# A change to a kernel

A Trainium2 kernel in raw Bass. Each change is traced through the code before it is run; then its result is given, and at the end why.

## The inputs

From the reference program:

~~~python
D_MODEL = 1024
BATCH = 1
SEQ = 128
DEPTH = 2
DEC_BATCH = 1
DEC_SEQ = 512
PAST_LEN = 128
GRID_W = 64
MLA_HEADS = 8
Q_LORA = 384
KV_LORA = 256
QK_NOPE = 64
QK_ROPE = 32
V_HEAD = 64
MLA_W = MLA_HEADS * V_HEAD
SOFTMAX_SCALE = (QK_NOPE + QK_ROPE) ** -0.5
ROPE_BASE = 10000.0
Q_BLOCK = 128
CONV_W = 256
CONV_K = 31
GMLP_W = 256
GMLP_GROUPS = 4
GMLP_CHUNK = 128
POOL_W = 256
POOL_WINDOWS = (2, 4, 8, 16)
POOL_GROUPS = 4
N_BRANCH = 4
D_FF = 2816
FFN_K = 3
NORM_EPS = 1e-6
OFF_KV = Q_LORA
OFF_CONV = OFF_KV + KV_LORA + QK_ROPE
OFF_GMLP = OFF_CONV + 2 * CONV_W
OFF_POOL = OFF_GMLP + 2 * GMLP_W
OFF_GATE = OFF_POOL + POOL_W
D_IN = OFF_GATE + N_BRANCH * D_MODEL
kernel_name = "hybrid_diffusion_parallel_mla_conv_gmlp_pool_step"
~~~

The reference program's inputs, by name, type and shape:

~~~text
x_prompt: float32 [1, 128, 1024]
x_sample: float32 [1, 512, 1024]
cache_ckv: float32 [1, 2, 128, 256]
cache_kpe: float32 [1, 2, 128, 32]
c: float32 [1, 1024]
c_ctx: float32 [1024]
ada_w: float32 [2, 1024, 6144]
ada_b: float32 [2, 6144]
pre_mix_g: float32 [2, 1024]
post_mix_g: float32 [2, 1024]
pre_ffn_g: float32 [2, 1024]
post_ffn_g: float32 [2, 1024]
w_in: float32 [2, 1024, 6048]
b_gate: float32 [2, 4096]
q_norm_g: float32 [2, 384]
w_q_b: float32 [2, 384, 768]
kv_norm_g: float32 [2, 256]
w_kv_b: float32 [2, 256, 1024]
w_o_mla: float32 [2, 512, 1024]
conv_dw: float32 [2, 31, 256]
conv_dw_b: float32 [2, 256]
conv_ln_g: float32 [2, 256]
conv_ln_b: float32 [2, 256]
w_conv_out: float32 [2, 256, 1024]
gmlp_ln_g: float32 [2, 256]
gmlp_ln_b: float32 [2, 256]
gmlp_ws: float32 [2, 4, 128, 128]
gmlp_bs: float32 [2, 4, 128]
w_gmlp_out: float32 [2, 256, 1024]
pool_w: float32 [2, 4, 64, 64]
pool_scale: float32 [2, 256]
w_pool_out: float32 [2, 256, 1024]
w_out: float32 [2, 1024, 1024]
ffn_up: float32 [2, 1024, 5632]
ffn_dw: float32 [2, 3, 5632]
ffn_dw_b: float32 [2, 5632]
ffn_down: float32 [2, 2816, 1024]
~~~

## The kernel

This version passes the check below. Parts that the changes do not touch are left out, as marked.

~~~python
from contextlib import ExitStack
import numpy as np
import concourse.bass as bass
from concourse import mybir
from concourse.alu_op_type import AluOpType as ALU
F32 = mybir.dt.float32
F32R = mybir.dt.float32r
I32 = mybir.dt.int32
ACT = mybir.ActivationFunctionType
AX = mybir.AxisListType
P = 128
DEPTH = 2
D_MODEL = 1024
DC = D_MODEL // P
SEQ, DEC_SEQ, PAST = 128, 512, 128
# ... lines 16 to 24 left out
HALO = CONV_K // 2
D_FF = 2816
FFC = D_FF // P
# ... lines 28 to 36 left out
CONV_TOK = SEQ + 2 + DEC_SEQ + 2
HALF = TOK // 2
REGIONS = ((0, SEQ, 0), (SAMPLE0, DEC_SEQ, 1))
NBLK = 5
# ... lines 41 to 63 left out
ADA_MIX, ADA_G = 2 * DC, DC
# ... lines 65 to 100 left out
BRANCH_CHUNKS = ((0, 4), (6, 2), (8, 2), (4, 2))
# ... lines 102 to 109 left out
PARAMS = (("pre_mix_g", DC), ("post_mix_g", DC), ("pre_ffn_g", DC), ("post_ffn_g", DC), ("q_norm_g", QC), ("kv_norm_g", KVC),
          ("b_gate", 4 * DC), ("conv_dw", 2 * CONV_K), ("conv_dw_b", 2), ("conv_ln_g", 2), ("conv_ln_b", 2), ("pool_scale", 2),
          ("ffn_dw", 3 * 2 * FFC), ("ffn_dw_b", 2 * FFC), ("ada_b", 48))
PCOL, NPARAM = {}, 0
for _name, _n in PARAMS:
    PCOL[_name] = NPARAM
# ... lines 116 to 118 left out
EDGE = 8
# ... lines 120 to 124 left out
def trunk_kernel(nc, x_in, cond_in, w_ada, w_lin, w_merge, w_pair, params_in, tables_in, ctx_ckv, ctx_kpe, const_in,
                 y_out, ckv_out, kpe_out):
    with ExitStack() as ctx:
        end = [16512]
        def sb(name, words, dt=F32, at=None, shape=None):
            offset = end[0] if at is None else at
            if at is None:
# ... lines 132 to 146 left out
        par = sb("par", NPARAM)
# ... lines 148 to 225 left out
        up_x = u("up_x", 0, 4 * 648, shape=[4, 648])
        up_y = u("up_y", E0, 4 * CONV_TOK, shape=[4, CONV_TOK])
        up_t = u("up_t", 4 * 648, 2 * CONV_TOK, shape=[2, CONV_TOK])
# ... lines 229 to 250 left out
            return ps[lo:hi, 2 * s + g, 0:(SEQ, DEC_SEQ)[g]]
        def two(ap):
            return ap.rearrange("p (a b) -> p a b", a=2)
        def sem(name):
            return ctx.enter_context(nc.semaphore(name))
        const_in_place = sem("const_in_place")
        x_loaded = sem("x_loaded")
        raw_loaded = [sem(f"raw_loaded{s}") for s in range(SLOTS)]
        raw_empty = [sem(f"raw_empty{s}") for s in range(SLOTS)]
        w_split = [sem(f"w_split{s}") for s in range(SLOTS)]
        w_used = [sem(f"w_used{s}") for s in range(SLOTS)]
        set_full = [sem(f"set_full{s}") for s in range(4)]
        set_empty = [sem(f"set_empty{s}") for s in range(4)]
        layer_free = sem("layer_free")
        par_loaded = sem("par_loaded")
        ws_loaded = sem("ws_loaded")
        ada_loaded = sem("ada_loaded")
        ada_pre_loaded = [sem(f"ada_pre_loaded{i}") for i in range(ADA_LOADS)]
        ada_pre_summed = sem("ada_pre_summed")
        inv_ready = sem("inv_ready")
        ada_summed = sem("ada_summed")
        mod_ready = sem("mod_ready")
        conv1_done = sem("conv1_done")
        ctx_loaded = sem("ctx_loaded")
        pw_loaded = sem("pw_loaded")
        pw_used = sem("pw_used")
        cond_tanh = sem("cond_tanh")
        cond_ready = sem("cond_ready")
        sum_ready = sem("sum_ready")
        diag_ready = sem("diag_ready")
        x_new = sem("x_new")
        x_summed = sem("x_summed")
        par_free = sem("par_free")
        tables_loaded = sem("tables_loaded")
        gain_ready = sem("gain_ready")
        yb_ready = sem("yb_ready")
        sq2_ready = sem("sq2_ready")
        sq2_used = sem("sq2_used")
        sq_ready = sem("sq_ready")
        sq_used = sem("sq_used")
        t_ready = sem("t_ready")
        hi_ready = sem("hi_ready")
        h_ready = sem("h_ready")
        p1_copied = sem("p1_copied")
        gmlp_in = sem("gmlp_in")
        gmlp_norm = sem("gmlp_norm")
        pool_x_free = sem("pool_x_free")
        pool_ready = sem("pool_ready")
        conv_in = sem("conv_in")
        conv_done = sem("conv_done")
        conv_norm = sem("conv_norm")
        conv_pre = sem("conv_pre")
        conv_silu = sem("conv_silu")
        qkv_ready = sem("qkv_ready")
        qkv_out = sem("qkv_out")
        q_part = sem("q_part")
        q_sum = sem("q_sum")
        q_hi_ready = sem("q_hi_ready")
        q_ready = sem("q_ready")
        k_ready = sem("k_ready")
        attn_ready = sem("attn_ready")
        sums_ready = sem("sums_ready")
        br_part = sem("br_part")
        br_ready = sem("br_ready")
        gate_ready = sem("gate_ready")
        merge_sum = sem("merge_sum")
        mg_part = sem("mg_part")
# ... lines 318 to 323 stand in the diff
        a_ready = sem("a_ready")
        pool_steps = sem("pool_steps")
        y_stored = sem("y_stored")
        def ring_round(L, phase, k):
            return L * RING_LAYER + (RING0[phase] + k)
        def set_use(L, phase, s, k):
            return L * SET_LAYER[s] + (SET_PRE[s] + SET0[phase][s] + k)
        def attn_use(L, item, k=0):
            s, n = ATTN_USE[item]
            return set_use(L, "attn", s, n + k)
        def ada_trio(L, k):
            return L * 2 * ADA_TRIOS + k
        def late_trio(L, k):
            return L * 2 * ADA_TRIOS + (ADA_TRIOS + k)
        def pre_tiles(i):
            t = range(i * ADA_MIX // ADA_LOADS, (i + 1) * ADA_MIX // ADA_LOADS)
            return t[0::2], t[1::2]
        def mods(L, k):
            return L * 2 * ADA_TRIOS + (1 + k)
        block = ctx.enter_context(nc.Block())
        @block.sync
        def _(sp):
            sp.dma_start(const[:, :], const_in).then_inc(const_in_place, 16)
            sp.dma_start(cond[:, :, :], cond_in).then_inc(const_in_place, 16)
            def load_linear(L, phase, first_round, rounds):
                with sp.Fori(0, rounds) as r:
                    for s in range(SLOTS):
                        sp.wait_ge(raw_empty[s], ring_round(L, phase, first_round + 1) + r)
                        src = w_lin[bass.ds(L * LIN_BLOCKS + r * SLOTS + (LIN0[phase] + first_round * SLOTS + s), 1)]
                        sp.dma_start(w_raw[:, s, :], src.rearrange("a p n -> (a p) n")).then_inc(raw_loaded[s], 16)
            with sp.Fori(0, DEPTH) as L:
                sp.wait_ge(par_free, L + 1)
                sp.dma_start(par[:, :], params_in[bass.ds(L, 1)].rearrange("a p n -> (a p) n")).then_inc(par_loaded, 16)
                load_linear(L, "p1", 0, 1)
                sp.wait_ge(ada_pre_loaded[1], 16)
                sp.wait_ge(layer_free, L + 1)
                sp.dma_start(tables[:, :], tables_in[bass.ds(L, 1), :, 0:1024].rearrange("a p n -> (a p) n")).then_inc(tables_loaded, 16)
                load_linear(L, "p1", 1, 1)
                sp.wait_ge(h_ready, L * 2 * DC + DC)
                sp.dma_start(ckv[:, :, DEC_SEQ:KEYS], ctx_ckv[bass.ds(L, 1)].rearrange("a p c n -> (a p) c n")).then_inc(ctx_loaded, 16)
                sp.dma_start(kpe[:, DEC_SEQ:KEYS], ctx_kpe[bass.ds(L, 1)].rearrange("a p n -> (a p) n")).then_inc(ctx_loaded, 16)
                sp.dma_start(ws_t[:, :], tables_in[bass.ds(L, 1), :, 1024:1536].rearrange("a p n -> (a p) n")).then_inc(ws_loaded, 16)
                load_linear(L, "p1", 2, P1_BLOCKS // SLOTS - 2)
                for p in range(N_PAIRS):
                    sp.wait_ge(pw_used, L * N_PAIRS + (p + 1))
                    sp.dma_start(pw[:, :], w_pair[bass.ds(L * N_PAIRS + p, 1)].rearrange("a p n -> (a p) n")).then_inc(pw_loaded, 16)
                with sp.Fori(0, DC) as d:
                    at = 0
                    for b, n in enumerate(MERGE_SIZES):
                        s, k = b % SLOTS, b // SLOTS
                        sp.wait_ge(raw_empty[s], ring_round(L, "merge", k + 1) + d * MERGE_ROUNDS)
                        src = w_merge[bass.ds(L * DC + d, 1), :, at * P:(at + n) * P]
                        sp.dma_start(w_raw[:, s, 0:n * P], src.rearrange("a p n -> (a p) n")).then_inc(raw_loaded[s], 16)
                        at += n
                load_linear(L, "out", 0, OUT_BLOCKS // SLOTS)
                load_linear(L, "up", 0, UP_BLOCKS // SLOTS)
                load_linear(L, "down", 0, DOWN_BLOCKS // SLOTS)
            for c in range(DC):
                sp.wait_ge(x_new, c + 1)
                sp.dma_start(y_out[c], x[:, c, :]).then_inc(y_stored, 16)
            sp.wait_ge(y_stored, 16 * DC)
        @block.gpsimd
        def _(pool):
            for s in range(SLOTS):
                pool.sem_inc(raw_empty[s], 1)
            pool.sem_inc(pw_used, 1)
            def split(L, phase, r, nth, s, n, step=None):
# ... lines 391 to 395 left out
                pool.tensor_scalar(w_hi[:, s, 0:n * P], raw, 1.0, 0.0, ALU.mult, ALU.add)
# ... lines 397 to 403 left out
            def split_linear(L, phase, rounds, first=0):
                with pool.Fori(0, rounds - first) as r:
                    for s in range(SLOTS):
                        split(L, phase, r, first, s, TILES)
            for s in range(SLOTS):
                pool.sem_inc(w_used[s], 1)
            with pool.Fori(0, DEPTH) as L:
# ... lines 411 to 415 left out
                for k in range(CONV_K):
                    dst = conv_tmp[:, 0:CLEN] if k else conv_acc[:, 0, 0:CLEN]
                    pool.tensor_scalar(dst, conv_x[:, 0, k:k + CLEN], par[:, PCOL["conv_dw"] + k:PCOL["conv_dw"] + k + 1],
                                       0.0 if k else par[:, PCOL["conv_dw_b"]:PCOL["conv_dw_b"] + 1], ALU.mult, ALU.add)
                    pool.drain()
                    if k:
                        pool.tensor_tensor(conv_acc[:, 0, 0:CLEN], conv_acc[:, 0, 0:CLEN], dst, ALU.add)
# ... lines 423 to 425 left out
                for k in range(CONV_1, CONV_K):
                    pool.tensor_scalar(conv_tmp[:, 0:CLEN], conv_x[:, 1, k:k + CLEN],
                                       par[:, PCOL["conv_dw"] + CONV_K + k:PCOL["conv_dw"] + CONV_K + k + 1], 0.0, ALU.mult, ALU.add)
                    pool.drain()
                    pool.tensor_tensor(conv_acc[:, 1, 0:CLEN], conv_acc[:, 1, 0:CLEN], conv_tmp[:, 0:CLEN], ALU.add)
# ... lines 431 to 439 left out
        def _(pe):
# ... lines 441 to 490 left out
            def ada(n, s):
                pe.wait_ge(ada_summed, n)
                for t in range(ADA_TRIO):
                    for g in range(2):
                        at = HALF + 2 * t + g
                        pe.matmul(ps[:, 2 * s, at:at + 1], ada_part[:, g, t, :], ones[:, 0:1], start=True, stop=True)
# ... lines 497 to 511 left out
            def output_sums(L, phase, n_sum, n_diag, xy, sq2, src):
# ... lines 513 to 515 left out
                for i, part in enumerate((xy, sq2)):
                    for b in range(NBLK):
                        at = NBLK * i + b
                        last = pe.matmul(ps[:, 6, at:at + 1], part[:, BLOCK_COL[b]:BLOCK_COL[b] + P], ones[:, 0:1], start=True, stop=True)
# ... lines 520 to 541 left out
            with pe.Fori(0, DEPTH) as L:
# ... lines 543 to 643 left out
                def shift_rows(h):
                    s = opened(("t", h))
                    taken(("m", h, 3))
                    for j in range(NBLK):
                        bank, at = (0, j * P) if j < 4 else (1, 0)
                        last = pe.matmul(ps[0:QK + 1, 2 * s + bank, at:at + P], neg_max[:, j:j + QK + 1], ident_r[:, :], start=True, stop=True)
# ... lines 650 to 668 left out
                def weighted(h, b):
# ... lines 670 to 679 left out
                    at = (b % 2) * DEC_SEQ
                    if b < 5:
                        pe.matmul(ps[:, 2 * s, :], vals, probs_t[b // 2 % 2][:, at:at + DEC_SEQ], start=(b == 0), stop=(b == 4))
                    else:
                        pe.matmul(ps[:, 2 * s + 1, 0:SEQ], vals, probs_t[0][:, at:at + SEQ], start=True, stop=True).then_inc(set_full[s], 1)
# ... lines 685 to 691 left out
                def conv_to_tokens(k, blocks):
                    s = opened(("c", k))
                    for i, b in enumerate(blocks):
                        at = 0 if b == 0 else SEQ + HALO + (b - 1) * P
                        for c in range(2):
                            last = pe.transpose(ps[:, 2 * s + i // 2, (i % 2) * 256 + c * P:(i % 2) * 256 + (c + 1) * P],
                                                conv_acc[:, c, at:at + P], ident)
# ... lines 699 to 746 left out
                with pe.Fori(0, DC) as d:
                    b0 = gate = 0
                    for s, half, branch in MERGE_PLAN:
# ... lines 750 to 758 left out
                        else:
                            first, n = BRANCH_CHUNKS[branch]
                            pe.wait_ge(br_ready, L * 10 + BRANCH_SPLIT[branch])
                            rhs = lambda k, first=first: (br_hi[:, first + k, :], br_lo[:, first + k, :])
# ... lines 763 to 805 left out
                def last_chunks(q, first):
                    end = (q + 1) * FFC - 1
                    for s in range(4):
                        for n in range(first, end + 1):
# ... lines 810 to 836 left out
        def _(ac):
            def full(L, phase, s, k):
                ac.wait_ge(set_full[s], set_use(L, phase, s, k + 1))
            def square(dst, src, L, n, first, i=0):
                ac.wait_ge(sq_used, L * SQ_LAYER + (n + (1 if first else 0)) + i)
# ... lines 842 to 845 left out
            def chunk(t, k):
                return t[:, bass.ds(k, 1), :].rearrange("p a b -> p (a b)")
# ... lines 848 to 854 left out
            def next_h(L, phase, k, n, n_inv, hx, inv):
                keep_inv_rms(L, phase, 1, k, n_inv, inv)
                for c in range(DC):
                    ac.wait_ge(t_ready, n * DC + (c + 1))
                    for c0, m, g in REGIONS:
                        last = ac.activation(h_hi[:, c, c0:c0 + m], hx[:, c % 2, c0:c0 + m], ACT.Identity, bias=mod_b[:, c, g:g + 1])
                    last.then_inc(hi_ready, 1)
            def output_tile(s, c, L, n, first=False):
                ac.activation(yb[:, c, 0:SAMPLE0], ps[:, 2 * s, 0:SAMPLE0], ACT.Copy, scale=mod_g[:, c, 0:1])
                ac.activation(yb[:, c, SAMPLE0:HALF], ps[:, 2 * s, SAMPLE0:HALF], ACT.Copy, scale=mod_g[:, c, 1:2])
                ac.activation(yb[:, c, HALF:TOK], ps[:, 2 * s + 1, 0:HALF], ACT.Copy, scale=mod_g[:, c, 1:2]).then_inc(yb_ready, 1)
                square(two(sq[:, s % 2, :]), halves(s), L, n, first)
# ... lines 867 to 875 left out
            ac.activation(cond_t[:, :, :], cond[:, :, :], ACT.Tanh, scale=0.5).then_inc(cond_tanh, 1)
            def load_ada(L, n, i=0):
                row = L * (2 * ADA) + (ADA_MIX + n * ADA_TRIO) + i * ADA_TRIO
                ac.dma_start(ada_raw[:, :, :], w_ada[bass.ds(row, ADA_TRIO)].rearrange("a p n -> p a n")).then_inc(ada_loaded, 16)
            def keep_ada(s, dst, t=0, n=ADA_TRIO):
                at = HALF + 2 * t
                return ac.activation(dst.rearrange("p a b -> p (a b)"), ps[:, 2 * s, at:at + 2 * n], ACT.Copy)
# ... lines 883 to 895 left out
            with ac.Fori(0, DEPTH) as L:
# ... lines 897 to 927 left out
                for c in range(2):
                    s = tile_done(10 + 3 * c)
                    ac.activation(two(br[:, 2 + c, :]), halves(s), ACT.Tanh, scale=0.5).then_inc(set_empty[s], 1)
# ... lines 931 to 943 left out
                ac.dma_start(ckv_out[bass.ds(L, 1)].rearrange("a p c n -> (a p) c n"), ckv[:, :, KEYS:NKEY]).then_inc(qkv_out, 16)
                ac.dma_start(kpe_out[bass.ds(L, 1)].rearrange("a p n -> (a p) n"), kpe[:, KEYS:NKEY]).then_inc(qkv_out, 16)
# ... lines 946 to 976 left out
                def exponential(h, i):
                    s = attn_full(("s", h, i))
                    n = (1024, 1024, KEYS)[i]
                    ac.activation(probs_t[i % 2][:, 0:n], line(s, n), ACT.Exp, scale=SOFTMAX_SCALE).then_inc(set_empty[s], 1)
# ... lines 981 to 985 left out
                def pool_scaled(c):
                    s = attn_full(("pool", c))
                    ac.activation(two(br[:, 8 + c, :]), halves(s), ACT.Copy, scale=par[:, PCOL["pool_scale"] + c:PCOL["pool_scale"] + c + 1])\
# ... lines 989 to 1016 left out
                def convolution_branch():
                    for c in range(2):
                        full(L, "lnback", 2 + c, 0)
                        for c0, m, g in REGIONS:
                            last = ac.activation(br[:, 4 + c, c0:c0 + m], region(2 + c, g), ACT.Identity,
                                                 scale=par[:, PCOL["conv_ln_g"] + c:PCOL["conv_ln_g"] + c + 1],
                                                 bias=par[:, PCOL["conv_ln_b"] + c:PCOL["conv_ln_b"] + c + 1])
                        last.then_inc(set_empty[2 + c], 1)
                        ac.wait_ge(set_empty[2 + c], set_use(L, "lnback", 2 + c, 2))
                        for c0, m, g in REGIONS:
                            last = ac.activation(hx[:, c, c0:c0 + m], br[:, 4 + c, c0:c0 + m], ACT.Tanh, scale=0.5)
                        last.then_inc(conv_pre, 1)
                convolution_branch()
                ac.wait_ge(attn_ready, (L + 1) * HEADS + 1)
                ac.wait_ge(qkv_out, (L + 1) * 32)
                for n, c in enumerate(SPLIT_ORDER):
                    if n == BRANCH_SPLIT[2]:
                        ac.wait_ge(conv_silu, (L + 1) * 2)
                        load_ada(L, 0)
                    ac.activation(br_hi[:, c, :], br[:, c, :], ACT.Copy).then_inc(br_part, 1)
                ac.wait_ge(br_ready, (L + 1) * 10)
                def merge_step(d):
                    for b, (s, k) in enumerate((s, k) for s, k, branch in MERGE_PLAN if branch is None):
                        ac.wait_ge(set_full[s], set_use(L, "merge", s, k + 1) + d * 2)
                        ac.sem_inc(w_used[GATE_LAST_SLOT[b]], 1)
                        if b == 3:
                            load_ada(L, 1, d)
                            keep_ada(s, mod[:, bass.ds(d * ADA_TRIO + ADA, ADA_TRIO), :]).then_inc(mod_ready, 1)
                        if b == 0:
                            ac.wait_ge(merge_sum, (L * DC + d) + 1)
                        elif b >= 2:
                            ac.wait_ge(set_empty[b], set_use(L, "merge", b, 1) + d * 2 + 1)
                        ac.activation(two(gate_t[:, b % 2, :]), halves(s), ACT.Tanh, scale=0.5, bias=half_gate[:, bass.ds(d + BRANCHES[b] * DC, 1)])\
                            .then_inc(gate_ready, 1)
                        ac.wait_ge(gate_ready, (L * DC + d) * 4 + (b + 1))
                        ac.sem_inc(set_empty[s], 1)
                    ac.wait_ge(merge_sum, (L * DC + d) + 2)
                    dst = mg_hi[:, d, :] if isinstance(d, int) else chunk(mg_hi, d)
                    ac.activation(dst, macc[:, :], ACT.Copy, scale=0.5).then_inc(mg_part, 1)
                with ac.Fori(0, DC) as d:
                    merge_step(d)
                ac.wait_ge(mg_ready, (L + 1) * DC)
                ac.wait_ge(gain_ready, 2 * L + 1)
                for i in range(2):
                    for j in range(4):
                        full(L, "out", j, i)
                        if j == 3:
                            ac.sem_inc(w_used[SLOTS - 1], 1)
                        if i == 1 and j == 0:
                            load_ada(L, ADA_TRIOS + 1)
                            keep_ada(j, mod[:, FFC:ADA, :], 0, 2)
                            keep_ada(j, mod[:, 2:3, :], 2, 1).then_inc(mod_ready, 1)
                        c = 4 * i + j
                        output_tile(j, c, L, SQ_OUT + c)
                        square_of_scaled(c, out_sq2, L * 2 * DC + c)
                keep_inv_rms(L, "gap2", 2, 0, L * NINV + 3, inv_rms)
                next_h(L, "gap2", 1, L * 2 + 1, L * NINV + 4, hx_up, inv_up)
                def up_step(i, first=False, last=False, keep=None, row=None, trio=None, ada_set=0):
                    for j in range(4):
                        q = j // 2
                        if last and j == 3:
                            hi_part(0, 0)
                            hi_part(1, 1)
                        ac.wait_ge(set_full[j], set_use(L, "up", j, 1) + i)
                        if last and j == 3:
                            ac.sem_inc(w_used[SLOTS - 1], 1)
                        if j == ada_set and keep is not None:
                            if keep == "rows":
                                load_ada(L, ADA_TRIOS + trio[0] + 1, trio[1])
                                keep_ada(j, mod[:, bass.ds(row, ADA_TRIO), :]).then_inc(mod_ready, 1)
                            else:
                                keep_ada(j, mod[:, FFC - 1:FFC, :], 0, 1)
                                keep_ada(j, mod[:, 0:2, :], 1, 2).then_inc(mod_ready, 1)
                        if j % 2 == 0:
                            ac.wait_ge(up_conv, L * FFC + (q + 1) + i * 2)
                        s0 = 2 + SEQ + 2
                        ac.activation(up_x[:, j, 2:2 + SEQ], ps[:, 2 * j, 0:SEQ], ACT.Copy)
                        ac.activation(up_x[:, j, s0:s0 + HALF - SAMPLE0], ps[:, 2 * j, SAMPLE0:HALF], ACT.Copy)
# ... lines 1095 to 1100 stand in the diff
                            ac.wait_ge(up_conv, L * FFC + (q + 3) + i * 2)
                            ac.activation(up_t[:, q, :], up_y[:, 2 * q, :], ACT.Tanh, scale=0.5).then_inc(up_tanh, 1)
                def hi_part(n, k, i=0):
                    if isinstance(i, int) and n in (FFC + 2, FFC + 3, 2 * FFC - 1):
                        ac.wait_ge(w_used[(n - 4) % SLOTS], ring_round(L, "down", (n - 4) // SLOTS + 2))
                    elif n >= 2 and n not in (FFC, FFC + 1, 2 * FFC - 3, 2 * FFC - 2):
                        ac.wait_ge(w_used[(n - 2) % SLOTS], ring_round(L, "down", (n - 2) // SLOTS + 2) + i)
                    if n < FFC:
                        ac.wait_ge(act_ready, L * FFC + (n + 1) + i * SLOTS)
                    src = act[:, k, :] if isinstance(k, int) else chunk(act, k)
                    ac.activation(a_part_of(n, True), src, ACT.Copy).then_inc(a_part, 1)
                up_step(0, first=True)
                with ac.Fori(0, 3) as r:
                    up_step(r * 3 + 1, keep="rows", row=r * (2 * ADA_TRIO) + ADA_TRIO, trio=(1, r * 2), ada_set=1)
                    up_step(r * 3 + 2, keep="rows", row=r * (2 * ADA_TRIO) + 2 * ADA_TRIO, trio=(2, r * 2), ada_set=3)
                    up_step(r * 3 + 3)
                up_step(FFC // 2 - 1, last=True, keep="last", ada_set=1)
                def outputs(q):
                    for s in range(4):
                        full(L, "down", s, q)
                        if s == 3:
                            ac.sem_inc(w_used[((q + 1) * FFC - 1) % SLOTS], 1)
                        output_tile(s, 4 * q + s, L, SQ_DOWN + 4 * q + s, q == 0 and s == 0)
                        if q == 1:
                            square_of_scaled(DC // 2 + s, down_sq2, L * 2 * DC + DC + DC // 2 + s)
                for k in range(3, 2 + SLOTS):
                    hi_part(k, k)
                with ac.Fori(1, (FFC - 2) // SLOTS) as i:
                    for k in range(2, 2 + SLOTS):
                        hi_part(k, i * SLOTS + k, i)
                hi_part(FFC, 0)
                hi_part(FFC + 1, 1)
                ac.wait_ge(gain_ready, 2 * L + 2)
                outputs(0)
                for k in range(2, 2 + SLOTS):
                    hi_part(FFC + k, k)
                    square_of_scaled(k - 2, down_sq2, L * 2 * DC + DC + k - 2)
                with ac.Fori(1, (FFC - 2) // SLOTS - 1) as i:
                    for k in range(2, 2 + SLOTS):
                        hi_part(FFC + k, i * SLOTS + k, i)
                for n in range(FFC + LAST4, 2 * FFC):
                    hi_part(n, n - FFC)
                outputs(1)
                ac.sem_inc(layer_free, 1)
                keep_inv_rms(L, "tail", 2, 0, L * NINV + 5, inv_rms)
        @block.vector
        def _(dv):
            def full(L, phase, s, k):
                dv.wait_ge(set_full[s], set_use(L, phase, s, k + 1))
            def chunk(t, k):
                return t[:, bass.ds(k, 1), :].rearrange("p a b -> p (a b)")
            def add_square(sums, b, L, n, i=0):
                dv.wait_ge(sq_ready, L * SQ_LAYER + (n + 1) + i)
                dv.tensor_tensor(sums[:, :], sums[:, :], sq[:, b, :], ALU.add).then_inc(sq_used, 1)
                dv.drain()
            def inverse_root(src, scale):
                dv.tensor_scalar(var_e, src, scale, EPS, ALU.mult, ALU.add)
                dv.drain()
                dv.tensor_scalar(rstd.bitcast(I32), var_e.bitcast(I32), -0.5, 1597463007.0, ALU.mult, ALU.add)
                dv.drain()
                for _ in range(3):
                    dv.tensor_tensor(nw_a, rstd, rstd, ALU.mult)
                    dv.drain()
                    dv.scalar_tensor_tensor(out=nw_b, in0=nw_a, scalar=-0.5, in1=var_e, op0=ALU.mult, op1=ALU.mult)
                    dv.drain()
                    dv.scalar_tensor_tensor(out=rstd, in0=nw_b, scalar=1.5, in1=rstd, op0=ALU.add, op1=ALU.mult)
                    dv.drain()
# ... lines 1168 to 1175 left out
            def output_norms(L, phase, dst, dst_next):
# ... lines 1177 to 1180 left out
                dv.scalar_tensor_tensor(out=nw_b, in0=ps[:, 6, 0:NBLK], scalar=2.0, in1=nw_a, op0=ALU.mult, op1=ALU.add)
# ... lines 1182 to 1185 left out
                dv.tensor_tensor(x_sq, x_sq, nw_a, ALU.add)
# ... lines 1187 to 1198 left out
            def add_products(c, L, n, xy, xy_sum, sq2, sq2_sum):
                dv.tensor_tensor(xy_sum[:, :], xy_sum[:, :], xy[:, :], ALU.add)
                dv.wait_ge(sq2_ready, n + 1)
                dv.tensor_tensor(sq2_sum[:, :], sq2_sum[:, :], sq2[:, c % 2, :], ALU.add).then_inc(sq2_used, 1)
                dv.drain()
            def sum_tiles(raw, acc, signal):
                n = raw.shape[1]
                for k in range(DC):
                    for g in range(2):
# ... lines 1208 to 1210 left out
                        else:
                            last = dv.scalar_tensor_tensor(out=acc[:, g, 0:n, :], in0=w, scalar=cond[:, k, g:g + 1],
                                                           in1=acc[:, g, 0:n, :], op0=ALU.mult, op1=ALU.add)
# ... lines 1214 to 1219 left out
            def output_gain(tile, ada_tile, post_g):
                bias = par[:, PCOL["ada_b"] + ada_tile:PCOL["ada_b"] + ada_tile + ADA_G, None].broadcast_to([P, ADA_G, 2])
                dv.tensor_tensor(mod[:, tile:tile + ADA_G, :], mod[:, tile:tile + ADA_G, :], bias, ALU.add)
                dv.drain()
                g = par[:, PCOL[post_g]:PCOL[post_g] + DC, None].broadcast_to([P, DC, 2])
                dv.tensor_tensor(mod_g[:, :, :], mod[:, tile:tile + ADA_G, :], g, ALU.mult)
                dv.drain()
            def update_x(c):
                dv.tensor_tensor(yb[:, c, :], yb[:, c, :], inv_rms[:, :], ALU.mult)
                dv.drain()
                return dv.tensor_tensor(x[:, c, :], x[:, c, :], yb[:, c, :], ALU.add)
            def next_mod(L, n_mod, tile, ada_tile, pre_g):
                dv.wait_ge(mod_ready, n_mod)
                m = mod[:, tile:tile + ADA_MIX, :]
                bias = par[:, PCOL["ada_b"] + ada_tile:PCOL["ada_b"] + ada_tile + ADA_MIX, None].broadcast_to([P, ADA_MIX, 2])
                dv.tensor_tensor(m, m, bias, ALU.add)
                dv.drain()
                g = par[:, PCOL[pre_g]:PCOL[pre_g] + DC, None].broadcast_to([P, DC, 2])
                dv.scalar_tensor_tensor(out=mod_a[:, :, :], in0=mod[:, tile + DC:tile + 2 * DC, :], scalar=1.0, in1=g, op0=ALU.add, op1=ALU.mult)
                dv.tensor_copy(mod_b[:, :, :], mod[:, tile:tile + DC, :])
                dv.drain()
            def next_h(L, n, n_inv, hx, inv):
# ... lines 1242 to 1247 left out
                for c in range(DC + 1):
# ... lines 1249 to 1256 left out
                    if c >= 1:
                        dv.wait_ge(hi_ready, n * DC + c)
                        for c0, m, g in REGIONS:
                            last = dv.scalar_tensor_tensor(out=h_lo[:, c - 1, c0:c0 + m], in0=hx[:, (c - 1) % 2, c0:c0 + m],
                                                           scalar=mod_b[:, c - 1, g:g + 1], in1=h_hi[:, c - 1, c0:c0 + m],
                                                           op0=ALU.add, op1=ALU.subtract)
# ... lines 1263 to 1279 left out
            def rotate(dst, pe_rows, swapped_rows):
# ... lines 1281 to 1283 left out
                return dv.tensor_tensor(dst, hx[64:96, 0, 0:DEC_SEQ], hx[64:96, 1, 0:DEC_SEQ], ALU.add)
# ... lines 1285 to 1293 left out
            dv.tensor_scalar(cond_t[:, :, :], cond_t[:, :, :], 0.5, 0.5, ALU.mult, ALU.add)
# ... lines 1295 to 1313 left out
            with dv.Fori(0, DEPTH) as L:
                dv.wait_ge(par_loaded, (L + 1) * 16)
                dv.tensor_scalar(half_gate[:, :], par[:, PCOL["b_gate"]:PCOL["b_gate"] + 4 * DC], 0.5, None, ALU.mult)
# ... lines 1317 to 1337 left out
                for c in range(QC):
                    for c0, m, g in REGIONS:
                        dv.scalar_tensor_tensor(out=qa[:, c, c0:c0 + m], in0=qa[:, c, c0:c0 + m], scalar=par[:, PCOL["q_norm_g"] + c:PCOL["q_norm_g"] + c + 1],
# ... lines 1341 to 1344 left out
                for c in range(KVC):
                    for c0, m, g in REGIONS:
                        to = 0 if g else KEYS
                        dv.scalar_tensor_tensor(out=ckv[:, c, to:to + m], in0=kv_raw[:, c, c0:c0 + m], scalar=par[:, PCOL["kv_norm_g"] + c:PCOL["kv_norm_g"] + c + 1],
# ... lines 1349 to 1360 left out
                def gated_input(c):
                    dv.wait_ge(p1_copied, L * 10 + (7 + 2 * c))
                    dv.tensor_scalar(br[:, 2 + c, :], br[:, 2 + c, :], 0.5, 0.5, ALU.mult, ALU.add)
# ... lines 1364 to 1368 left out
                def pool_sums(c):
                    dv.wait_ge(p1_copied, L * 10 + (8 + 2 * c))
                    n = PPAD
                    dv.tensor_tensor(sum_a[:, 1:n], pool_x[:, 0:n - 1], pool_x[:, 1:n], ALU.add)
                    dv.drain()
                    dv.tensor_tensor(sum_b[:, 2:n - 1], sum_a[:, 1:n - 2], sum_a[:, 3:n], ALU.add)
                    dv.drain()
                def pool_wide_sums():
                    n = PPAD
                    dv.tensor_tensor(sum_a[:, 4:n - 3], sum_b[:, 2:n - 5], sum_b[:, 6:n - 1], ALU.add)
                    dv.drain()
                    dv.tensor_tensor(sum_b[:, 8:n - 7], sum_a[:, 4:n - 11], sum_a[:, 12:n - 3], ALU.add)
                    dv.drain()
                def pool_means(c):
# ... lines 1383 to 1385 left out
                    for g, m in enumerate((SEQ, DEC_SEQ)):
                        p0 = EDGE + (SEQ + EDGE) * g
                        for side in range(2):
                            at = p0 + side * (m - EDGE)
                            dv.tensor_tensor(sum_a[:, at:at + EDGE], sum_a[:, at:at + EDGE], edge[:, c, side, :], ALU.mult)
# ... lines 1391 to 1409 left out
                for i, op in enumerate((ALU.mult, ALU.add)):
# ... lines 1411 to 1416 left out
                for c in range(2):
                    full(L, "p1", c, 5)
                    t = tables[:, 512 + c * P:512 + (c + 1) * P]
                    dv.tensor_tensor(hx[:, c, 0:SEQ], region(c, 0), t, ALU.add)
                    dv.tensor_tensor(hx[:, c, SAMPLE0:SAMPLE0 + DEC_SEQ].rearrange("p (a b) -> p a b", a=4),
                                     region(c, 1).rearrange("p (a b) -> p a b", a=4), t[:, None, :].broadcast_to([P, 4, P]), ALU.add)
# ... lines 1423 to 1428 left out
                tap1 = PCOL["conv_dw"] + CONV_K
                dv.tensor_scalar(conv_acc[:, 1, 0:CLEN], conv_x[:, 1, 0:CLEN], par[:, tap1:tap1 + 1],
                                 par[:, PCOL["conv_dw_b"] + 1:PCOL["conv_dw_b"] + 2], ALU.mult, ALU.add)
# ... lines 1432 to 1438 left out
                def rotated(h):
# ... lines 1440 to 1449 left out
                    dv.tensor_tensor(hx[64:96, 0, 0:DEC_SEQ], hx[64:96, 0, 0:DEC_SEQ], hx[64:96, 1, 0:DEC_SEQ], ALU.add).then_inc(q_sum, 1)
# ... lines 1451 to 1480 left out
                def taps(first, n):
                    for k in range(first, first + n):
                        dv.scalar_tensor_tensor(out=conv_acc[:, 1, 0:CLEN], in0=conv_x[:, 1, k:k + CLEN], scalar=par[:, tap1 + k:tap1 + k + 1],
                                                in1=conv_acc[:, 1, 0:CLEN], op0=ALU.mult, op1=ALU.add)
# ... lines 1485 to 1508 left out
                    if h % 2 == 1:
                        keys_rest(h // 2 + 1)
                    for j in range(4):
                        row_max(h + 1, j)
                        if h == 2:
                            taps(7 + j, 1)
                head_out(HEADS - 2)
                s, _ = ATTN_USE[("c", 1)]
                dv.wait_ge(set_empty[s], attn_use(L, ("c", 1), 2))
                def conv_src(b):
                    return conv_tok[:, b, :]
                statistics(conv_src)
                moments()
                standardise(conv_tok, conv_src)
                dv.sem_inc(conv_norm, 1)
                head_out(HEADS - 1)
                for n, c in enumerate(SPLIT_ORDER):
                    if n == BRANCH_SPLIT[2]:
                        for b in range(2):
                            dv.wait_ge(conv_pre, L * 2 + (b + 1))
                            for c0, m, g in REGIONS:
                                dv.tensor_scalar(hx[:, b, c0:c0 + m], hx[:, b, c0:c0 + m], 0.5, 0.5, ALU.mult, ALU.add)
                            dv.drain()
                            for c0, m, g in REGIONS:
                                last = dv.tensor_tensor(br[:, 4 + b, c0:c0 + m], br[:, 4 + b, c0:c0 + m], hx[:, b, c0:c0 + m], ALU.mult)
                            last.then_inc(conv_silu, 1)
                        dv.drain()
                    dv.wait_ge(br_part, L * 10 + (n + 1))
                    dv.tensor_tensor(br_lo[:, c, :], br[:, c, :], br_hi[:, c, :], ALU.subtract).then_inc(br_ready, 1)
                def merge_step(d):
                    for b, (s, k) in enumerate((s, k) for s, k, branch in MERGE_PLAN if branch is not None):
                        if b == 1:
                            ada(ada_trio(L, 1) + d)
                        dv.wait_ge(set_full[s], set_use(L, "merge", s, k + 1) + d * 2)
                        dv.sem_inc(w_used[BRANCH_LAST_SLOT[b]], 1)
                        dv.wait_ge(gate_ready, (L * DC + d) * 4 + (b + 1))
                        dst = macc if b == 0 else mtmp
                        dv.scalar_tensor_tensor(out=two(dst[:, :]), in0=two(gate_t[:, b % 2, :]), scalar=1.0, in1=halves(s),
                                                op0=ALU.add, op1=ALU.mult).then_inc(set_empty[s], 1)
                        dv.drain()
                        if b:
                            last = dv.tensor_tensor(macc[:, :], macc[:, :], mtmp[:, :], ALU.add)
                            if b == 3:
                                last.then_inc(merge_sum, 1)
                            dv.drain()
                    dv.wait_ge(mg_part, L * DC + d + 1)
                    dv.scalar_tensor_tensor(out=chunk(mg_lo, d), in0=macc[:, :], scalar=0.5, in1=chunk(mg_hi, d),
                                            op0=ALU.mult, op1=ALU.subtract).then_inc(mg_ready, 1)
                    dv.drain()
                with dv.Fori(0, DC) as d:
                    merge_step(d)
                dv.wait_ge(mod_ready, mods(L, ADA_TRIOS))
                output_gain(MOD_MIX_G, ADA_MIX, "post_mix_g")
                dv.sem_inc(gain_ready, 1)
                ada(late_trio(L, 1))
                next_mod(L, mods(L, ADA_TRIOS), MOD_FFN, ADA, "pre_ffn_g")
                clear_sums(out_xy_sum, out_sq2_sum)
                for c in range(DC):
                    cross(c, L, L * 2 * DC + c, out_xy)
                    add_square(sq_sum, c % 2, L, SQ_OUT + c)
                    if c == DC - 1:
                        dv.sem_inc(sum_ready, 1)
                    add_products(c, L, L * 2 * DC + c, out_xy, out_xy_sum, out_sq2, out_sq2_sum)
                dv.sem_inc(sum_ready, 1)
                output_norms(L, "gap2", diag_up, diag_up2)
                next_h(L, L * 2 + 1, L * NINV + 4, hx_up, inv_up)
                for j in range(4):
                    dv.memset(up_x[:, j, 0:2], 0.0)
                    dv.memset(up_x[:, j, 2 + SEQ:4 + SEQ], 0.0)
                    dv.memset(up_x[:, j, 2 + CONV_TOK - 2:4 + CONV_TOK], 0.0)
                dv.drain()
                def up_step(i, last_step=False, trio=None, before=0):
                    for q in range(2):
                        if trio is not None and q == before:
                            ada(trio)
                        def col(name, v, tap=0):
                            at = PCOL[name] + tap * 2 * FFC + 2 * q + v
                            return par[:, i * 4 + at:i * 4 + at + 1] if isinstance(i, int) else par[:, bass.ds(i * 4 + at, 1)]
# ... lines 1587 to 1602 stand in the diff
                            lo_part(2, 2)
                        dv.wait_ge(up_tanh, L * FFC + (q + 1) + i * 2)
                        dv.scalar_tensor_tensor(out=up_t[:, q, :], in0=up_t[:, q, :], scalar=1.0, in1=up_y[:, 2 * q, :], op0=ALU.add, op1=ALU.mult)
                        dv.drain()
                        dst = act[:, 2 * i + q, :] if isinstance(i, int) else chunk(act, i * 2 + q)
                        for c0, m, g in REGIONS:
                            at = c0 + 2 * g
                            last = dv.scalar_tensor_tensor(out=dst[:, c0:c0 + m], in0=up_t[:, q, at:at + m], scalar=0.5,
                                                           in1=up_y[:, 2 * q + 1, at:at + m], op0=ALU.mult, op1=ALU.mult)
                        last.then_inc(act_ready, 1)
                def lo_part(n, k, i=0):
                    dv.wait_ge(a_part, L * 2 * FFC + (n + 1) + i * SLOTS)
                    src = act[:, k, :] if isinstance(k, int) else chunk(act, k)
                    dv.tensor_tensor(a_part_of(n, False), src, a_part_of(n, True), ALU.subtract).then_inc(a_ready, 1)
                up_step(0, trio=late_trio(L, 2))
                with dv.Fori(0, 3) as r:
                    up_step(r * 3 + 1, trio=late_trio(L, 3) + r * 2, before=1)
                    up_step(r * 3 + 2)
                    up_step(r * 3 + 3, trio=late_trio(L, 4) + r * 2)
                up_step(FFC // 2 - 1, last_step=True)
                for k in range(3, 2 + SLOTS):
                    lo_part(k, k)
                with dv.Fori(1, (FFC - 2) // SLOTS - 1) as i:
                    for k in range(2, 2 + SLOTS):
                        lo_part(k, i * SLOTS + k, i)
                clear_sums(down_xy_sum, down_sq2_sum)
                dv.wait_ge(mod_ready, mods(L, 2 * ADA_TRIOS))
                output_gain(MOD_FFN_G, 2 * ADA - ADA_G, "post_ffn_g")
                dv.sem_inc(gain_ready, 1)
                dv.sem_inc(par_free, 1)
                for n in range(LAST4, FFC):
                    lo_part(n, n)
                lo_part(FFC, 0)
                lo_part(FFC + 1, 1)
                for s in range(4):
                    add_square(sq_sum, s % 2, L, SQ_DOWN + s)
                for k in range(2, 2 + SLOTS):
                    c = k - 2
                    lo_part(FFC + k, k)
                    cross(c, L, L * 2 * DC + DC + c, down_xy)
                    add_products(c, L, L * 2 * DC + DC + c, down_xy, down_xy_sum, down_sq2, down_sq2_sum)
                with dv.Fori(1, (FFC - 2) // SLOTS - 1) as i:
                    for k in range(2, 2 + SLOTS):
                        lo_part(FFC + k, i * SLOTS + k, i)
                for n in range(FFC + LAST4, 2 * FFC):
                    lo_part(n, n - FFC)
                for c in range(4, DC):
                    cross(c, L, L * 2 * DC + DC + c, down_xy)
                    add_square(sq_sum, c % 2, L, SQ_DOWN + c)
                    if c == DC - 1:
                        dv.sem_inc(sum_ready, 1)
                    add_products(c, L, L * 2 * DC + DC + c, down_xy, down_xy_sum, down_sq2, down_sq2_sum)
                dv.sem_inc(sum_ready, 1)
                output_norms(L, "tail", diag, diag_next)
            dv.wait_ge(inv_ready, DEPTH * NINV + 1)
            for c in range(DC):
                update_x(c).then_inc(x_new, 1)
                dv.drain()
def _tiles(w, cols):
    n_l, k, _ = w.shape
    t = np.stack([w[:, :, c:c + P] for c in cols], 1)
    return t.reshape(n_l, len(cols), k // P, P, P).transpose(0, 1, 3, 2, 4)
def _blocks(t):
    n_l, n, _, k, _ = t.shape
    return t.reshape(n_l, n, P, k // TILES, WBLK).transpose(0, 1, 3, 2, 4).reshape(n_l, -1, P, WBLK)
def _first_group(b, first):
    n_l = b.shape[0]
    g = b[:, first:first + 8].reshape(n_l, 4, 2, P, TILES, P).transpose(0, 2, 4, 3, 1, 5).reshape(n_l, 8, P, WBLK)
    return np.concatenate([b[:, :first], g, b[:, first + 8:]], 1)
# ... lines 1672 to 1696 left out
def kernel(**inputs):
# ... lines 1698 to 1724 left out
        after = ada[n + 1, :ADA_MIX] if n + 1 < ld else np.zeros_like(ada[0, :ADA_MIX])
# ... lines 1726 to 1744 left out
    parts["ffn_dw"] = interleaved(a["ffn_dw"])
    parts["ffn_dw_b"] = interleaved(a["ffn_dw_b"][:, None, :])
# ... lines 1747 to 1774 left out
~~~

## The check

Each version is built for the chip and then run in the instruction-level simulator with its race detector on. The run must end, and the outputs must be finite and agree with the reference within bounds. A version can fail by a data race, a semaphore race, a deadlock, NaN or inf, wrong values, a read of memory that it has not written, or a refusal by the build. The simulator fills memory that was never written with NaN and refuses most reads of bytes that still belong to an earlier tile.

## Change 1, to the kernel above

~~~diff
--- before.py
+++ after.py
@@ -318,6 +318,7 @@
         mg_ready = sem("mg_ready")
         up_copied = sem("up_copied")
         up_conv = sem("up_conv")
+        up_mid = sem("up_mid")
         up_tanh = sem("up_tanh")
         act_ready = sem("act_ready")
         a_part = sem("a_part")
@@ -1095,6 +1096,13 @@
                         ac.activation(up_x[:, j, s0 + HALF - SAMPLE0:s0 + DEC_SEQ], ps[:, 2 * j + 1, 0:HALF], ACT.Copy).then_inc(up_copied, 1)
                         ac.wait_ge(up_copied, L * (2 * FFC) + (j + 1) + i * 4)
                         ac.sem_inc(set_empty[j], 1)
+                        def col(name, tap=0):
+                            at = PCOL[name] + tap * 2 * FFC + j
+                            return par[:, i * 4 + at:i * 4 + at + 1] if isinstance(i, int) else par[:, bass.ds(i * 4 + at, 1)]
+                        if not first and j % 2 == 0:
+                            ac.wait_ge(act_ready, L * FFC + (q - 1) + i * 2)
+                        ac.activation(up_y[:, j, :], up_x[:, j, 2:2 + CONV_TOK], ACT.Identity, scale=col("ffn_dw", 1), bias=col("ffn_dw_b"))\
+                            .then_inc(up_mid, 1)
                         if j % 2 == 1:
                             if last and j == 3:
                                 hi_part(2, 2)
@@ -1587,16 +1595,14 @@
                         if last_step and q == 1:
                             lo_part(0, 0)
                             lo_part(1, 1)
-                        dv.wait_ge(up_copied, L * (2 * FFC) + (2 * q + 2) + i * 4)
-                        for v in range(2):
-                            j = 2 * q + v
-                            dv.tensor_scalar(up_y[:, j, :], up_x[:, j, 2:2 + CONV_TOK], col("ffn_dw", v, 1), col("ffn_dw_b", v), ALU.mult, ALU.add)
+                        dv.wait_ge(up_mid, L * (2 * FFC) + (2 * q + 2) + i * 4)
                         for tap in (0, 2):
-                            dv.drain()
                             for v in range(2):
                                 j = 2 * q + v
                                 last = dv.scalar_tensor_tensor(out=up_y[:, j, :], in0=up_x[:, j, 1 + tap:1 + tap + CONV_TOK], scalar=col("ffn_dw", v, tap),
                                                                in1=up_y[:, j, :], op0=ALU.mult, op1=ALU.add)
+                            if tap == 0:
+                                dv.drain()
                         last.then_inc(up_conv, 1)
                         dv.drain()
                         if last_step and q == 1:
~~~

### Trace

1. The diff, hunk by hunk.
   - Hunk 1 adds the semaphore `up_mid`.
   - Hunk 2 (ScalarE, `up_step`) adds a helper `col`, a wait on `act_ready` at j = 0 and 2 when not `first`, and an Identity activation. That reads `up_x[:, j, 2:646]`, `par` scale and bias, writes `up_y[:, j, :]`, and increments `up_mid`.
   - Hunk 3 (VectorE, `up_step`) drops the wait on `up_copied` and the two centre-tap `tensor_scalar` instructions. It waits on `up_mid` instead, and keeps a drain between taps 0 and 2.

2. Arithmetic and indices.
   - The old centre tap used `col("ffn_dw", v, 1)`, that is PCOL + 1·44 + 2q + v + 4i. The new one uses PCOL + 44 + j + 4i, and j = 2q + v. At i = 0, j = 3 both give offset 47; at i = 10, j = 3 both give 87.
   - The bias is PCOL["ffn_dw_b"] + j + 4i, also the same.
   - The Trainium skill gives ACTIVATE as func(scale·in + bias) with per-partition pointer operands, so x·w + b is legal. All operands are SBUF F32 except any unprinted dtype override.
   - Inside the Fori, i is an expression and `bass.ds` is taken, as for other dynamic columns. The values match.

3. Counts of `up_mid`.
   - ScalarE increments it once per j, 4 per step, over 11 steps: 44 = 2·FFC per layer.
   - VectorE waits for L·44 + 2q + 2 + 4i. At i = 0, q = 0 that is 2 (j = 0, 1); i = 5, q = 1 gives 24; i = 10, q = 1 gives 44. At L = 1, i = 0, q = 0 it is 46.
   - Only one engine increments it, and each wait names the full prefix, so no different increment can meet it.

4. Copies into `up_x` before the new read.
   - The third copy increments `up_copied`, and `ac.wait_ge(up_copied, L * (2 * FFC) + (j + 1) + i * 4)` precedes the activation. Count at i = 0, j = 0 is 1; at i = 10, j = 3 it is 44.
   - The copies therefore landed. `up_mid` comes after that wait, so VectorE is also ordered behind them.

5. Does ScalarE overwrite `up_y` before VectorE has finished with it?
   - The product reads `up_y[:, 2q]` indirectly and `up_y[:, 2q+1]`, then increments `act_ready`. Step i−1, half q leaves L·22 + 2(i−1) + q + 1 = L·22 + 2i + q − 1.
   - The added wait is exactly `L * FFC + (q - 1) + i * 2`. i = 1, q = 0 waits for 1; i = 5, q = 1 for 10; i = 10, q = 1 for 20. That closes reuse in the steady state.
   - The wait at even j covers the following odd j. The tanh read is before `up_tanh`, which VectorE meets before `act_ready`.

6. Can the new waits form a cycle?
   - At step i, ScalarE does j = 0, 1, giving `up_mid` 4i + 2. VectorE then does half 0 and increments `up_conv`; ScalarE's wait `(q + 3) + i * 2` before the tanh fits a starting credit of two. The setup line is left out, but the first wait at q = 0, i = 0 needs 1 before any printed increment, so a credit must exist.
   - VectorE's half-1 wait needs j = 2, 3, which follow the tanh of half 0.
   - In the last step, `lo_part(0, 0)` and `lo_part(1, 1)` need the `hi_part` calls that ScalarE issues at j = 3, before it waits `set_full[3]`; `hi_part(2, 2)` follows the new activation of j = 3, and `lo_part(2, 2)` comes after `up_conv`. No cycle appears.

7. `par` lifetime. VectorE's `par_free` comes after its last `up_step`, which needed `up_mid` 44, so the reload cannot overtake ScalarE's reads. ScalarE's first read of `par` here follows data that VectorE produced after `par_loaded`.

8. VectorE drains.
   - Tap 0 now adds to `up_y` written by ScalarE, covered by `up_mid`. Tap 2 reads tap 0's result, and the drain under `if tap == 0` stands between them.
   - After tap 2, `last.then_inc(up_conv, 1)` comes with completion of v = 1 on an in-order queue, then a drain. Unchanged.

9. Who writes every column of `up_x[:, j, 2:646]`?
   - CONV_TOK = 128 + 2 + 512 + 2 = 644. The copies write 2:130, and 132:644 in two pieces (s0 = 132).
   - Columns 130:132 and 644:646 come only from VectorE: `dv.memset(up_x[:, j, 2 + SEQ:4 + SEQ], 0.0)` and `dv.memset(up_x[:, j, 2 + CONV_TOK - 2:4 + CONV_TOK], 0.0)`, the latter being 644:648.
   - Formerly every read of those columns was on VectorE, after the `dv.drain()` that ends the memsets. The new activation reads them on ScalarE.

10. Is ScalarE's first such read (i = 0, j = 0) ordered after the memsets?
   - Its waits are `set_full[0]`, `up_conv` ≥ L·22 + 1, and its own `up_copied`. With `first=True` the `act_ready` wait is skipped.
   - `up_conv`: at L = 0 the level comes from the starting credit; at L = 1 it was reached in layer 0. Neither follows this layer's memset.
   - `set_full[0]` comes from TensorE's up products, which need the h tiles. Those are signalled within `next_h(L, L * 2 + 1, ...)`, printed before the memset loop. A signal before the memsets in VectorE's order says nothing about their completion.
   - `set_empty` and `w_used` for this phase are raised at earlier points, and GpSimd's splitting waits on weights.

11. Could another VectorE signal lie between?
   - From the memsets to the first `up_mid` wait, the printed VectorE code has only the drain and `ada(late_trio(L, 2))`, which leads to `ada_summed`.
   - The product of that trio is kept by ScalarE in `up_step(r * 3 + 1, keep="rows", ..., ada_set=1)`, set 1 of step 1. It is therefore in a later use of set 1, after set 0 of step 0 on TensorE.
   - TensorE's own up lines are left out. No printed wait makes set 0 of step 0 depend on this trio.
   - The first VectorE signal ScalarE meets after the memsets is `up_conv` at j = 1, `(q + 3)` = 3. By then activations j = 0 and 1 have already read the gaps. For j = 2 and 3 that wait does give the order.

12. Is the overlap harmless? The 0.0 values probably arrive during the first long matmul group, so the numbers are likely right. The accesses still touch the same bytes from two engines with no semaphore between: a write by VectorE and a read by ScalarE of `up_x[:, 0, 130:132]`, and likewise j = 1. The Trainium skill says engines run independently and synchronise only through semaphores.

13. First write of `up_y` by ScalarE in a layer. `up_y` at E0 shares space with earlier buffers, whose layout is left out. Nothing is charged there.

14. Weighing. Indices, counts, reuse of `up_y` and freedom from deadlock close. The unordered pair in steps 9 to 11 occurs in layer 0 at step 0, j = 0, on every schedule, since no printed chain links the memset to the activation. The forecast is a data race on the `up_x` padding columns, reported before any value comparison.

Verdict before the run: it fails with a data race (chance of passing: 13 in 100).

### Result

The version failed with a data race.

~~~text
RaceCondition: Single-core race (core 0)
READ(up_x_124) without proper synchronization with prior op WRITE(up_x_124) which is DVE instruction #772, but this READ is only synchronized with DVE instructions through #770.
Prior Instruction I-9107 : DVE Memset out=[dt.float32@up_x_124_set+130:[[2592, 128], [1, 2]]] mode=Const constant=0 
Current Instruction I-6834 : ACT Activation out=[dt.float32@up_y_125_set:[[2576, 128], [1, 644]]] in=[dt.float32@up_x_124_set+2:[[2592, 128], [1, 644]], dt.float32@par_56_set+271:[[363, 128], [1, 1]], dt.float32@par_56_set+183:[[363, 128], [1, 1]], 0] func=ActivationFunctionType.Identity  update:S[up_mid]++1
~~~

## Trying a fix

Steps 9 to 11 found this: DVE instruction #772 is the memset of `up_x[:, 0, 130:132]`, and the new Identity read, starting at +2 for 644 columns, is synchronized only through #770. One signal after the closing drain must cover all four rows and both gaps.

~~~diff
--- before.py
+++ after.py
@@ -320,4 +320,5 @@
         up_conv = sem("up_conv")
         up_mid = sem("up_mid")
+        up_zeroed = sem("up_zeroed")
         up_tanh = sem("up_tanh")
         act_ready = sem("act_ready")
@@ -1118,4 +1119,5 @@
                     src = act[:, k, :] if isinstance(k, int) else chunk(act, k)
                     ac.activation(a_part_of(n, True), src, ACT.Copy).then_inc(a_part, 1)
+                ac.wait_ge(up_zeroed, L + 1)
                 up_step(0, first=True)
                 with ac.Fori(0, 3) as r:
@@ -1586,4 +1588,5 @@
                     dv.memset(up_x[:, j, 2 + CONV_TOK - 2:4 + CONV_TOK], 0.0)
                 dv.drain()
+                dv.sem_inc(up_zeroed, 1)
                 def up_step(i, last_step=False, trio=None, before=0):
                     for q in range(2):
~~~

VectorE raises `up_zeroed` once per layer after its drain, and ScalarE waits for L + 1, so every padding memset precedes the first Identity read. The same wait puts the first `up_y` write behind VectorE's earlier work on any shared space. VectorE needs nothing from `up_step` before that signal, so no cycle appears. The remaining risk is another engine's use of the space under `up_y`, whose layout is left out, which makes a pass likely but not certain. Chance of passing: 88 in 100.

The patched version passed the check.

The run confirms that the wait on `up_zeroed` removes the race and that no second fault stood behind it for the checker; the patched version was not run on a chip. It cures the fault and keeps the centre tap on ScalarE. The signal did not have to cover all four rows: only rows 0 and 1 lacked the order, since the `up_conv` wait of step 11 already ordered the reads of rows 2 and 3. Placed before `up_step(0, first=True)`, the wait also holds that step's first copies into `up_x`, which touch none of the padding, so their overlap with the memsets is given up.

## Why change 1 failed

The deciding rule comes from the message and the Trainium skill's overview: engines synchronise only through semaphores, and unsynchronised access to the same memory is a real hazard. In the passing kernel the centre tap ran on VectorE, behind the `dv.drain()` that ends the memsets. In change 1 a chip could read stale padding if VectorE is late. Whether it would in practice is not run.

The trace in hindsight. The forecast was right, with the right cause. Steps 9 to 11 decided it, and they hold. Steps 6, 10 and 11 rested partly on left-out TensorE and setup lines, and the message confirms the missing order. Step 12's "probably arrive" was a guess and stays not run. The patched version settles, for the checker, the doubts about `up_y` reuse, `par` lifetime and a cycle. It settles step 13's first `up_y` write only with the new wait in place, which also puts that write behind VectorE's earlier work.

To carry over. When an instruction moves to another engine, compare its whole read range with every writer, padding memsets included, and its write range with every reader and writer. A drain that ordered them on the old engine gives the new one nothing without a semaphore.
